# A change to a kernel

A Trainium2 kernel in raw Bass. Each change is traced through the code before it is run; then its result is given, and at the end why.

## The inputs

From the reference program:

~~~python
D_MODEL = 1024
BATCH = 1
SEQ = 2048
DEPTH = 1
SSM_HEADS = 16
SSM_HEAD_DIM = 64
SSM_INNER = SSM_HEADS * SSM_HEAD_DIM
SSM_GROUPS = 4
SSM_HEADS_PER_GROUP = SSM_HEADS // SSM_GROUPS
SSM_STATE = 128
SSM_CONV = 4
SSM_CHUNK = 128
SSM_CONV_DIM = SSM_INNER + 2 * SSM_GROUPS * SSM_STATE
ATTN_HEAD_DIM = 64
ATTN_SLOTS = 8
ATTN_PATTERNS = ((128, 1), (512, 4), (2048, 16))
ATTN_GROUPS = len(ATTN_PATTERNS)
ATTN_Q_WIDTH = ATTN_GROUPS * ATTN_SLOTS * ATTN_HEAD_DIM
ATTN_KV_WIDTH = ATTN_SLOTS * ATTN_HEAD_DIM
ATTN_BLOCK = 128
SC_WIDTH = 512
SC_CONV = 3
N_BRANCH = 3
NORM_EPS = 1e-6
SPLITS = (
    SSM_INNER,
    SSM_CONV_DIM,
    SSM_HEADS,
    ATTN_Q_WIDTH,
    ATTN_KV_WIDTH,
    ATTN_KV_WIDTH,
    ATTN_KV_WIDTH,
    SC_WIDTH,
    SC_WIDTH,
    SC_WIDTH,
    SC_WIDTH,
    N_BRANCH * D_MODEL,
)
IN_WIDTH = sum(SPLITS)
SPLIT_OFFSETS = tuple(int(o) for o in np.cumsum(SPLITS)[:-1])
kernel_name = "hybrid_ssd_dilated_attn_shortconv"
def setup_inputs(seed: int = 0) -> dict:
    key = jax.random.key(seed)
    ks = jax.random.split(key, 16)
    def nrm(k, shape, scale):
        return jax.random.normal(k, shape, jnp.float32) * scale
    x = nrm(ks[0], (BATCH, SEQ, D_MODEL), 1.0)
    norm_pre = 1.0 + nrm(ks[1], (DEPTH, D_MODEL), 0.05)
    norm_post = 1.0 + nrm(ks[2], (DEPTH, D_MODEL), 0.05)
    w_in = nrm(ks[3], (DEPTH, D_MODEL, IN_WIDTH), D_MODEL ** -0.5)
    ssm_conv_w = nrm(ks[4], (DEPTH, SSM_CONV, SSM_CONV_DIM), SSM_CONV ** -0.5)
    ssm_conv_b = nrm(ks[5], (DEPTH, SSM_CONV_DIM), 0.01)
    dt0 = jnp.exp(jax.random.uniform(ks[6], (DEPTH, SSM_HEADS), jnp.float32,
                                     math.log(1e-3), math.log(1e-1)))
    dt_bias = dt0 + jnp.log(-jnp.expm1(-dt0))
    a_log = jnp.log(jax.random.uniform(ks[7], (DEPTH, SSM_HEADS), jnp.float32, 1.0, 16.0))
    d_skip = 1.0 + nrm(ks[8], (DEPTH, SSM_HEADS), 0.05)
    ssm_norm = 1.0 + nrm(ks[9], (DEPTH, SSM_INNER), 0.05)
    sc_conv_w = nrm(ks[10], (DEPTH, SC_CONV, SC_WIDTH), SC_CONV ** -0.5)
    p_ssm = nrm(ks[11], (DEPTH, SSM_INNER, D_MODEL), SSM_INNER ** -0.5)
    p_attn = nrm(ks[12], (DEPTH, ATTN_KV_WIDTH, D_MODEL), ATTN_KV_WIDTH ** -0.5)
    p_sc = nrm(ks[13], (DEPTH, SC_WIDTH, D_MODEL), SC_WIDTH ** -0.5)
    w_out = nrm(ks[14], (DEPTH, D_MODEL, D_MODEL), D_MODEL ** -0.5)
    return {"x": x, "norm_pre": norm_pre, "norm_post": norm_post, "w_in": w_in,
            "ssm_conv_w": ssm_conv_w, "ssm_conv_b": ssm_conv_b, "dt_bias": dt_bias,
            "a_log": a_log, "d_skip": d_skip, "ssm_norm": ssm_norm, "sc_conv_w": sc_conv_w,
            "p_ssm": p_ssm, "p_attn": p_attn, "p_sc": p_sc, "w_out": w_out}
def setup_inputs(seed=0):
    import zlib
    import numpy as np
    out = dict(_drawn_inputs(seed))
    spreads = {}
    factors = {'ssm_conv_b': 6.037, 'd_skip': 9.164}
    for name, (base, spread) in spreads.items():
        noise = np.random.default_rng([zlib.crc32(name.encode()), seed]).standard_normal(out[name].shape)
        drawn = base * np.exp(spread * noise) if base else spread * noise
        out[name] = __import__('jax').numpy.asarray(drawn.astype(out[name].dtype))
    for name, factor in factors.items():
        out[name] = (out[name] * factor).astype(out[name].dtype)
    return out
~~~

## The kernel

This version passes the check below. Parts that the changes do not touch are left out, as marked.

~~~python
import itertools
from contextlib import ExitStack
import concourse.bass as bass
from concourse import mybir
F32 = mybir.dt.float32
F32R = mybir.dt.float32r
ALU = mybir.AluOpType
ACT = mybir.ActivationFunctionType
P = 128
SEQ, DM = 2048, 1024
KC = DM // P
TILES = SEQ // P
# ... lines 13 to 16 left out
HALF = SEQ // 2
# ... lines 18 to 81 left out
    first = {"z": C_Z, "xbc": C_XBC, "q": C_Q, "k": C_Q + 3 * KV, "v": C_Q + 4 * KV, "g": C_G, "gates": C_MERGE}[kind]
# ... lines 83 to 100 left out
def projection_stage(nc, w, d, kept, wt, v, v_all, ident, eps, spare, keep, last_stored):
    BPREP, TSTEP, DT, CHAIN = 1, 9, (41, 44), 46
    with ExitStack() as stack:
# ... lines 104 to 195 left out
        with nc.Block() as block:
            @block.sync
            def _(sp):
# ... lines 199 to 203 left out
                def store_set(u):
# ... lines 205 to 215 left out
                    elif kind == "v":
# ... lines 217 to 221 left out
                    elif kind == "sc":
# ... lines 223 to 335 left out
            def _(pool):
# ... lines 337 to 342 left out
                def lo(u, k):
                    pool.wait_ge(hi_made, PRODUCTS * (u - 1) + k + 1)
                    tt(w_lo[:, k], weight(u, k), w_hi[:, k], ALU.subtract).then_inc(w_made, 1)
                def add_sums(u):
# ... lines 347 to 350 left out
                    tt(sums[:, 1], sums[:, 0], a11, ALU.subtract).then_inc(sums_made, 1)
                    tt(sums[:, 2], a21, a11, ALU.subtract).then_inc(sums_made, 1)
                    pool.wait_ge(sums_made, 4 * u + 2)
                    tt(sums[:, 3], a12, sums[:, 1], ALU.subtract).then_inc(sums_made, 1)
                def first_set():
                    a11, a12, a21, a22 = (raw[m][:, 4 * k:4 * k + 4].rearrange("p c n -> p (c n)")
                                          for m in range(2) for k in range(2))
                    def split(k):
                        pool.tensor_copy(w_hi[:, k], weight(0, k)).then_inc(first_hi, 1)
                        pool.wait_ge(first_hi, k + 1)
                        tt(w_lo[:, k], weight(0, k), w_hi[:, k], ALU.subtract).then_inc(w_made, 1)
# ... lines 362 to 366 left out
                    tt(sums[:, 1], sums[:, 0], a11, ALU.subtract).then_inc(sums_made, 1)
# ... lines 368 to 370 left out
                    tt(sums[:, 2], a21, a11, ALU.subtract).then_inc(sums_made, 1)
# ... lines 372 to 374 left out
                    tt(sums[:, 3], a12, sums[:, 1], ALU.subtract).then_inc(sums_made, 1)
# ... lines 376 to 379 left out
                    tt(op_flat(5, 1), b_raw[B22], op_flat(5, 0), ALU.subtract).then_inc(op_ready[5], 1)
# ... lines 381 to 398 left out
                tt(flat_lo, raw[1].rearrange("p c n -> p (c n)"), flat_hi, ALU.subtract).then_inc(unit_made, 1)
# ... lines 400 to 495 left out
            def _(act):
# ... lines 497 to 543 left out
                def finish(u, m):
# ... lines 545 to 549 left out
                    elif kind == "v":
# ... lines 551 to 553 left out
                    elif kind == "xbc":
# ... lines 555 to 557 left out
                    elif kind == "sc" and i % 2 and m == 0:
# ... lines 559 to 624 left out
            def _(dve):
# ... lines 626 to 633 left out
                def lo_of(k, of, use):
                    dve.wait_ge(op_hi[k], use)
                    tt(op_flat(k, 1), of, op_flat(k, 0).bitcast(F32), ALU.subtract).then_inc(op_ready[k], 1)
# ... lines 637 to 650 left out
                for c in range(4):
                    stt(part(B11, c), acc[:, c], w_pre[:, c:c + 1], part(B11, c), ALU.mult, ALU.subtract).then_inc(t_made, 1)
                for c in range(4):
                    dve.wait_ge(ev_act, 5 + c)
                    dve.wait_ge(t_made, c + 1)
                    stt(acc[:, CV + c], acc[:, CV + c], w_pre[:, CV + c:CV + c + 1], part(B11, c), ALU.mult, ALU.subtract
                        ).then_inc(t_made, 1)
                dve.wait_ge(t2_hi, 4)
                tt(op_flat(1, 1), t2_raw, op_flat(1, 0).bitcast(F32), ALU.subtract).then_inc(op_ready[1], 1)
                dve.wait_ge(ev_act, 12)
                tt(b_raw[B12], b_raw[B12], b_raw[B22], ALU.subtract).then_inc(t_made, 1)
# ... lines 662 to 665 left out
                tt(b_raw[B21], b_raw[B21], t2_raw, ALU.subtract).then_inc(t_made, 1)
# ... lines 667 to 687 left out
                def finish(u):
# ... lines 689 to 693 left out
                    elif kind == "sc" and i % 2 == 0:
# ... lines 695 to 710 left out
                    elif kind == "sc":
# ... lines 712 to 718 left out
                for u in range(NSETS):
# ... lines 720 to 732 left out
                    if TSTEP <= u < TSTEP + 4:
# ... lines 734 to 736 left out
                        tt(part(B11), part(B12), part(B11), ALU.subtract).then_inc(tb_made, 1)
                        tt(part(B12), part(B12), part(B22), ALU.subtract).then_inc(tb_made, 1)
                        dve.wait_ge(tb_made, 4 * c + 2)
                        tt(part(B22), part(B22), part(B11), ALU.subtract).then_inc(tb_made, 1)
                        dve.wait_ge(tb_made, 4 * c + 3)
                        tt(part(B21), part(B21), part(B22), ALU.subtract).then_inc(tb_made, 1)
# ... lines 743 to 771 left out
                    elif (kind, i) == ("xbc", 0):
# ... lines 773 to 777 left out
                    if u == 2:
# ... lines 779 to 784 left out
                        tt(dt_w[:, :KC, HEADS:], dt_raw[:], dt_w[:, :KC, :HEADS].bitcast(F32), ALU.subtract
                           ).then_inc(dtw_made, 1)
                        dve.wait_ge(dtw_made, 3)
                        tt(dt_w[:, KC:, HEADS:], dt_sum[:], dt_w[:, KC:, :HEADS].bitcast(F32), ALU.subtract
# ... lines 789 to 838 left out
                    if u == NSETS - 1:
                        dve.wait_ge(b12_hi, 1)
                        tt(op_flat(1, 1), op_flat(1, 1).bitcast(F32), op_flat(1, 0).bitcast(F32), ALU.subtract
                           ).then_inc(b12_made, 1)
                    if u == CHAIN + 1:
# ... lines 844 to 846 left out
                        tt(t0, ps_last, v["cs"], ALU.subtract).then_inc(chain_dve, 1)
# ... lines 848 to 853 left out
def ssd_gates_stage(nc, w, d, h, wt, v, ident, eps, spare, keep, first):
    PAIRS, UNITS, ITEMS = TILES // 2, 3 * DM // P, 6
# ... lines 856 to 859 left out
    with ExitStack() as stack:
# ... lines 861 to 912 left out
        with nc.Block() as block:
# ... lines 914 to 965 left out
            def _(pool):
                def split(u, slot):
# ... lines 968 to 971 left out
                    pool.tensor_tensor(w_lo[:, slot], raw[:, 0], w_hi[:, slot], ALU.subtract).then_inc(w_made, 1)
                def chunks(i, last):
                    for k in range(2):
# ... lines 975 to 990 left out
                        elif not last:
# ... lines 992 to 1141 left out
            def _(dve):
# ... lines 1143 to 1147 left out
                dve.tensor_tensor(w_lo[:, 1], raw[:, 0], w_hi[:, 1].bitcast(F32), ALU.subtract).then_inc(w_made, 1)
# ... lines 1149 to 1194 left out
def load_first_block(sp, w, d, raw, y_lo, loaded, part):
    if part < 2:
        for c in range(4 * part, 4 * part + 4):
            sp.dma_start(y_lo[c].bitcast(F32), d["y_ssm"][c, :, :HALF]).then_inc(loaded, 16)
# ... lines 1199 to 1208 left out
FIRST_Y, FIRST_W, W_AHEAD, W_SPLIT = 4, 12, 5, 3
# ... lines 1210 to 1212 left out
def attention_stage(nc, w, d, ident, raw, y_lo, work, spare, first, split, att_all, handed, att_stored):
# ... lines 1214 to 1225 left out
    with ExitStack() as stack:
# ... lines 1227 to 1267 left out
        def evacuate(eng, rows, copy, duo):
# ... lines 1269 to 1274 left out
            elif width(g, b + 1) == 2 * P:
# ... lines 1276 to 1280 left out
        with nc.Block() as block:
            @block.sync
            def _(sp):
# ... lines 1284 to 1291 left out
                def load_v(pair, g):
# ... lines 1293 to 1300 left out
                    elif g == 1:
# ... lines 1302 to 1333 left out
                for i in range(PAIRS):
                    for g in range(3):
# ... lines 1336 to 1339 left out
                        if g == 0 and i + 1 < PAIRS:
# ... lines 1341 to 1344 left out
                            load_first_block(sp, w, d, raw, y_lo, next_loaded, i)
# ... lines 1346 to 1349 left out
            def _(pool):
# ... lines 1351 to 1364 left out
                pool.tensor_tensor(next_w_lo, raw[:, :FIRST_W], next_w_hi.bitcast(F32), ALU.subtract).then_inc(handed["w"], 1)
                for c in range(FIRST_Y):
                    pool.wait_ge(handed["y_hi"], c + 1)
                    pool.tensor_tensor(y_lo[c], y_lo[c].bitcast(F32), first_y_hi(spare, c).bitcast(F32), ALU.subtract
# ... lines 1369 to 1430 left out
            def _(act):
# ... lines 1432 to 1440 left out
                for x in range(QUADS + 1):
                    for half in range(2):
                        if x:
                            evacuate(act, 0, copy, 2 * x - 2 + half)
                        if x < QUADS:
                            exponential(4 * x + 2 * half)
                            exponential(4 * x + 2 * half + 1)
                    if x == W_AT:
                        act.wait_ge(next_loaded, 160)
                        copy(next_w_hi, raw[:, :FIRST_W]).then_inc(handed["w_hi"], 1)
                    if x in y_at:
                        c = y_at[x]
                        act.wait_ge(s_made, NS * (PAIRS - 1) + NB * (c // 2 + 1))
                        copy(first_y_hi(spare, c), y_lo[c].bitcast(F32)).then_inc(handed["y_hi"], 1)
            @block.vector
            def _(dve):
                for g in range(3):
                    dve.sem_inc(stored[g], 16 * stores[g])
                flat = lambda ap: ap.rearrange("p a k -> p (a k)")
                bands = [flat(band_runs[:]), flat(band[:]), flat(band[:])]
                def mask(j):
                    pair, (g, b) = j // NS, steps[j % NS]
                    if b == 0:
                        dve.wait_ge(stored[g], 16 * stores[g] * (pair + 1))
                    if j >= 4:
                        dve.wait_ge(exped, j - 3)
                    dve.wait_ge(s_made, j // 2 * 2 + 2)
                    n = width(g, b)
                    for sl in range(2):
                        last = dve.tensor_tensor_reduce(
                            out=scores[:, j % 4, sl, 2 * P - n:], in0=score_of(j, sl)[:, 2 * P - n:],
                            in1=bands[g][:, 2 * P - n:], scale=-HDIM ** -0.5, scalar=-NEG, op0=ALU.add, op1=ALU.min,
                            accum_out=att[g][:, b, 2 * OUT_W + sl:2 * OUT_W + sl + 1])
                    last.then_inc(masked, 1)
                def take(duo):
                    _, g, b = place(duo)
                    dve.wait_ge(o_made, duo + 1)
                    dve.tensor_copy(att[g][:, b:b + 2, :2 * OUT_W].rearrange("p b (s q) -> p b s q", q=OUT_W),
                                    ps_o[:, duo % 2].rearrange("p (b s) q -> p b s q", s=2)[:, :, :, :OUT_W]
                                    ).then_inc(o_taken, 1)
                dve.wait_ge(band_turn, 5)
                for x in range(QUADS + 2):
                    if x < QUADS:
                        mask(4 * x)
                        mask(4 * x + 1)
                    if 1 <= x <= QUADS:
                        evacuate(dve, 1, dve.tensor_copy, 2 * x - 2)
                    if x < QUADS:
                        mask(4 * x + 2)
                        mask(4 * x + 3)
                    if x >= 2:
                        take(2 * x - 4)
# ... lines 1493 to 1499 stand in the diff
    NM, UNITS, LATE, FULL, SECOND, SSM_N = DM // P, 20, 4, 8, 12, 8
    with ExitStack() as stack:
        s = Scope(nc, stack)
        y_hi_of_rest, y_lo_of_rest = s.sb("b_yhi", [P, 12, HALF], F32R), s.sb("b_ylo", [P, 8, HALF], F32R)
        y_hi = [first_y_hi(spare, c) for c in range(FIRST_Y)] + [y_hi_of_rest[:, c] for c in range(12)]
        w_hi, w_lo = (x[:].rearrange("p k (c n) -> p k c n", n=P) for x in split_keys)
        att = att_all[:, :N_ATT].rearrange("p (t g a q) -> p t g a q", t=2, g=3, q=PAIR + 4)
        g_t = att_all[:, N_ATT:N_ATT + N_GT].rearrange("p (q t) -> p q t", t=2 * P)
        flat = work[:].rearrange("p k t -> p (k t)")
        gate = flat[:, :3 * HALF].rearrange("p (b t) -> p b t", b=3)
        total = [flat[:, 3 * HALF:], total_odd[:]]
        top = s.sb("b_top", [P, 2, SLOTS])
        low = s.sb("b_low", [P, 2, 3, SLOTS])
        ex = s.sb("b_ex", [P, 2, 3, SLOTS])
        den = s.sb("b_den", [P, 2, SLOTS])
        ps = s.ps("b_ps", [P, KV // P, 2 * P])
        y_lo = y_lo_of_ssd + [y_lo_of_rest[:, c] for c in range(8)]
        y_raw = [lo.bitcast(F32) for lo in y_lo]
        sc_raw = {FIRST_SC + c: first_sc(work, c) for c in range(4)}
        ow_hi, ow_raw, m_raw, m_hi, m_lo = output_buffers(raw, work, spare, split_keys, att_all)
        att_loaded, g_loaded, low_made, ex_made, step, ex_scaled, part_made, part2_made, o_half, o_made, ya_hi_made = (
            s.sem("b_" + n) for n in ("att_loaded", "g_loaded", "low_r", "ex_r", "step", "exs_r", "part_r", "part2_r",
                                      "ohalf_r", "o_r", "yahi_r"))
        y_loaded = s.sems("b_y_loaded", 8)
        gate_loaded, gate_made, acc_made = (s.sems("b_" + n, 3) for n in ("gate_loaded", "gate_r", "acc_r"))
        partial_loaded, raw_loaded = s.sems("b_partial_loaded", 2), handed["raw_loaded"]
        w_hi_made, w_made, y_hi_made, y0_made = (handed[n] for n in ("w_hi", "w", "y_hi", "y0"))
        y1_made, share_made = s.sem("b_y1_r"), s.sem("b_share_r")
        w_first_hi, w_first_made = s.sem("b_wfirst_hi"), s.sem("b_wfirst_r")
        turned = s.sem("b_turned")
        gated = s.sem("b_gated")
        ya_made = s.sem("b_ya_r")
        y_stored = s.sem("b_y_stored")
        summed = s.sem("b_summed")
        acc_taken = s.sems("b_acc_taken", 3)
        late_loaded = s.sems("b_late_loaded", 4)
        o1_half, o1_made = s.sem("b_o1half_r"), s.sem("b_o1_r")
        def halves(t, g):
            return att[:, t, g, :, 1:1 + PAIR].rearrange("p a (s q) -> p a s q", q=HDIM)
        def share(t, g):
            return ex[:, t, g].rearrange("p (a s) -> p a s", s=2).unsqueeze(3).to_broadcast([P, SLOTS // 2, 2, HDIM])
        def chunks_of(u):
            return slice(0, 12) if u < LATE else slice(12, 16) if u < FULL else slice(0, 16)
        def raw_of(u, at):
            turn = 4 * (u - LATE + 1) % 16 if LATE <= u < FULL else 0
            return raw[:, turn - 4:turn] if turn else raw[:, at]
        def lanes(u, k):
            return [(0, 0), (1, 1)] if u < LATE else [(k, 2)] if u < FULL else [(0, 0), (1, 1), (2, 2)]
        def raw_count(u, part):
# ... lines 1549 to 1551 left out
        with nc.Block() as block:
            @block.sync
            def _(sp):
                def load_weights(first, u, branches=None):
                    m = u - (0 if first == 0 else LATE if first < SECOND else SECOND)
                    for br, (_, p, at, n) in enumerate(BRANCHES):
                        if branches is not None and br not in branches:
                            continue
                        if chunks_of(first).start <= at < chunks_of(first).stop:
                            sp.wait_ge(w_made, LATE if first == LATE else LATE + 2 + br if branches is not None else u)
                            to = raw_of(u if first == LATE else 0, slice(at, at + n))
                            sp.dma_start(to, w[p][0, :, bass.ds(m * P, P)].rearrange("(c p) n -> p c n", p=P)
                                         ).then_inc(late_loaded[u - LATE] if first == LATE else raw_loaded[at > 0], 16)
                def load_gate(lane, br, m, half):
                    block_of = (0, 2, 1)[br]
                    sp.dma_start(gate[:, lane], d["gates"][bass.ds(NM * block_of + m, 1), :, half * HALF:(half + 1) * HALF
                                                           ].rearrange("o p t -> p (o t)")).then_inc(gate_loaded[lane], 16)
                def load_y(br):
                    y, _, at, n = BRANCHES[br]
                    for c in range(n):
                        sp.dma_start(y_raw[at + c], d[y][c, :, HALF:]).then_inc(y_loaded[(at + c) // 2], 16)
                def total_of(m, half):
                    return d["merged"][bass.ds(m, 1), :, half * HALF:(half + 1) * HALF].rearrange("o p t -> p (o t)")
                def load_att(pair):
                    if pair:
                        sp.wait_ge(o_made, pair)
                        sp.wait_ge(o1_made, pair)
                    for g in (0, 2, 1):
                        if g == 1:
                            sp.wait_ge(turned, pair + 1)
                        sp.dma_start(att[:, :, g].rearrange("p t a q -> p t (a q)"),
                                     d["att"][g, pair * 2 * P:(pair + 1) * 2 * P].rearrange("(t p) a q -> p t (a q)", p=P)
                                     ).then_inc(att_loaded, 16)
                def load_late(u):
                    k = u % 2
                    sp.wait_ge(summed, max(u, LATE + 1))
                    load_gate(k, 2, u - LATE, 0)
                    sp.wait_ge(stored[k], 16 * (u // 2) + 16)
                    sp.dma_start(total[k], total_of(u - LATE, 0)).then_inc(partial_loaded[k], 16)
                for g, stores in enumerate((1, PATTERNS[1][1], 1)):
                    sp.wait_ge(att_stored[g], 16 * stores * (SLOTS // 2 + 1))
                load_att(0)
                for u in range(SECOND):
                    k = u % 2
                    merging = u < LATE or u >= FULL
                    pair = u if u < LATE else u - LATE
                    m = u if u < LATE else u - LATE
                    if u == LATE:
                        load_late(u)
                    if LATE <= u < FULL - 1:
                        load_late(u + 1)
                    for lane, br in lanes(u, k) if merging else ():
                        if u == 0:
                            sp.wait_ge(y0_made, FIRST_SC + lane + 1)
                        sp.wait_ge(summed, u + 1 if u < LATE else max(9, 2 * u - (7 if lane == 2 else 8)))
# ... lines 1607 to 1615 stand in the diff
                    ahead = {LATE - 2: range(LATE, FULL), LATE - 1: (), LATE: (), LATE + 1: (), LATE + 2: ()}
                    if u in (LATE, LATE + 1):
                        load_weights(FULL, FULL, (0,) if u == LATE else (1, 2))
                    for v in ahead.get(u, (u + 2,)):
                        load_weights(next(x for x in (SECOND, FULL, LATE, 0) if v >= x), v)
                    if u == SECOND - 1:
                        sp.wait_ge(acc_made[0], SECOND - 2)
                        load_y(0)
                    if u >= FULL:
                        sp.wait_ge(gated, pair + 2)
                        sp.dma_start(d["y_attn"][:, :, pair * 2 * P:(pair + 1) * 2 * P].rearrange("b p t -> p b t"), g_t
                                     ).then_inc(y_stored, 16)
                    if u < LATE:
                        load_att(u + 1)
                    elif FULL <= u < SECOND - 1:
                        load_att(pair + 1)
                    elif u == SECOND - 1:
                        sp.wait_ge(acc_made[1], SECOND - 2)
                        load_y(1)
                        sp.wait_ge(acc_made[2], SECOND - FULL)
                        sp.wait_ge(y_stored, 16 * 4 + 16)
                        load_y(2)
                    sp.wait_ge(summed, u + 2 if u < FULL else 2 * u - 5)
                    sp.dma_start(total_of(m, 0), total[k]).then_inc(stored[k], 16)
                def second_half(i, last):
                    for k in range(2):
                        u = SECOND + 2 * i + k
                        for lane, br in lanes(SECOND, k):
                            sp.wait_ge(summed, 2 * u - (7 if lane == 2 else 8))
                            load_gate(lane, br, 2 * i + k, 1)
                        if not last:
                            load_weights(SECOND, u + 2)
                        elif k:
                            sp.wait_ge(w_made, UNITS)
                            for c in range(W_SPLIT, W_AHEAD):
                                sp.dma_start(ow_raw[c], w["w_out"][0, c * P:(c + 1) * P, :]).then_inc(out_ahead[1 + c], 16)
                            break
                        sp.wait_ge(summed, 2 * u - 5)
                        sp.dma_start(total_of(2 * i + k, 1), total[k]).then_inc(stored[k], 16)
                with sp.Fori(0, NM // 2 - 1) as i:
                    second_half(i, False)
                for k in range(2):
                    sp.wait_ge(stored[k], 16 * (SECOND // 2) + 16)
                sp.wait_ge(y_stored, 16 * (SECOND - FULL) + 16)
                sp.dma_start(g_t.rearrange("p q t -> p (q t)").rearrange("p (b n) -> p b n", n=P),
                             d["merged"][:, :, :P].rearrange("b p t -> p b t")).then_inc(out_ahead[0], 16)
                sp.wait_ge(turned, SECOND - FULL + LATE + 1)
                for c in range(W_SPLIT):
                    sp.dma_start(ow_raw[c], w["w_out"][0, c * P:(c + 1) * P, :]).then_inc(out_ahead[1 + c], 16)
                second_half(NM // 2 - 1, True)
            @block.gpsimd
            def _(pool):
                pool.sem_inc(ya_made, 1)
                pool.sem_inc(w_first_made, 1)
                tt = pool.tensor_tensor
                def split(u, k, at):
                    if at.start == 0:
                        first = slice(0, SSM_N)
                        pool.wait_ge(w_first_hi, whole_unit(u) + 1 if isinstance(u, int) else u - 3)
                        tt(w_lo[:, k, first], raw[:, first], w_hi[:, k, first].bitcast(F32), ALU.subtract
                           ).then_inc(w_first_made, 1)
                        at = slice(SSM_N, at.stop)
                    pool.wait_ge(w_hi_made, u + 1)
                    tt(w_lo[:, k, at], raw_of(u if at.start == 12 else 0, at), w_hi[:, k, at].bitcast(F32), ALU.subtract
                       ).then_inc(w_made, 1)
                def weigh(pair):
                    window = lambda g: halves(0, g)
                    pool.wait_ge(ex_scaled, pair + 1)
                    tt(halves(0, 2), halves(0, 2), share(0, 2), ALU.mult).then_inc(part2_made, 1)
                    pool.wait_ge(part_made, 2 * pair + 1)
                    tt(window(0), window(0), window(1), ALU.add).then_inc(o_half, 1)
                    pool.wait_ge(o_half, pair + 1)
                    pool.wait_ge(part2_made, pair + 1)
# ... lines 1689 to 1694 stand in the diff
                        at = slice(u * 2 * P, (u + 1) * 2 * P)
                        pool.wait_ge(ya_hi_made, u + 1)
                        tt(y_lo_of_rest[:, 4:, at], g_t, y_hi_of_rest[:, 8:, at].bitcast(F32), ALU.subtract
                           ).then_inc(ya_made, 1)
                split(SECOND + 1, 1, chunks_of(SECOND))
                with pool.Fori(SECOND // 2 + 1, UNITS // 2) as i:
                    for k in range(2):
                        split(2 * i + k, k, chunks_of(SECOND))
            @block.scalar
            def _(act):
                for k in range(2):
                    act.sem_inc(stored[k], 16)
                act.sem_inc(y_stored, 16)
                act.sem_inc(w_first_hi, 1)
                copy = lambda to, of: act.activation(to, of, ACT.Copy)
                def hi_of_y(chunks):
                    for c in chunks:
                        act.wait_ge(y_loaded[c // 2], 32)
                        copy(y_hi[c], y_raw[c]).then_inc(y_hi_made, 1)
                def split(u, k, at, raw_at):
                    if isinstance(u, int) and LATE <= u < FULL:
                        act.wait_ge(late_loaded[u - LATE], 16)
                    else:
                        act.wait_ge(raw_loaded[0], raw_at[0])
                    v = u - 2
                    if not isinstance(u, int) or v >= FULL:
                        act.wait_ge(acc_made[2], v - FULL + 1)
                    elif v >= LATE:
                        act.wait_ge(acc_made[v % 2], v // 2 + 3)
                    elif v >= 0:
                        act.wait_ge(acc_made[1], v + 1)
                    if at.start == 0:
                        first = slice(0, SSM_N)
                        copy(w_hi[:, k, first], raw[:, first]).then_inc(w_first_hi, 1)
                        act.wait_ge(raw_loaded[1], raw_at[1])
                        at = slice(SSM_N, at.stop)
                    copy(w_hi[:, k, at], raw_of(u if at.start == 12 else 0, at)).then_inc(w_hi_made, 1)
                def shares_of_windows(pair):
                    act.wait_ge(low_made, pair + 1)
                    act.activation(ex[:], low[:], ACT.Exp, scale=-1.0).then_inc(ex_made, 1)
                def scale_windows(pair):
                    act.wait_ge(ex_scaled, pair + 1)
                    for g in (1, 2):
                        for a in range(SLOTS // 2):
                            for h in range(2):
                                part = att[:, 1, g, a, 1 + h * HDIM:1 + (h + 1) * HDIM]
                                last = act.activation(part, part, ACT.Copy, scale=ex[:, 1, g, 2 * a + h:2 * a + h + 1])
                    last.then_inc(share_made, 1)
                def gates(u, use):
                    for lane, _ in use:
                        n = use_of(lane, u)
                        act.wait_ge(gate_loaded[lane], 16 * n + 16)
                        act.activation(gate[:, lane], gate[:, lane], ACT.Sigmoid).then_inc(gate_made[lane], 1)
                for c in range(FIRST_Y, SSM_N):
                    copy(y_hi[c], y_raw[c]).then_inc(y_hi_made, 1)
                for u in range(SECOND):
                    split(u + 1, (u + 1) % 2, chunks_of(u + 1), [raw_count(u + 1, part) for part in range(2)])
                    if u == 0:
                        act.wait_ge(handed["sc_loaded"], 64)
                        for c in sc_raw:
                            copy(y_hi[c], sc_raw[c]).then_inc(y_hi_made, 1)
                    if u < LATE or u > FULL:
                        shares_of_windows(u if u < LATE else u - LATE)
                        scale_windows(u if u < LATE else u - LATE)
                    elif u == FULL - 1:
                        shares_of_windows(LATE)
                    gates(u, lanes(u, u % 2))
                    if u == FULL - 1:
                        scale_windows(LATE)
                act.wait_ge(acc_made[0], SECOND - 2)
                hi_of_y(range(SSM_N))
                act.wait_ge(acc_made[1], SECOND - 2)
                hi_of_y(range(SSM_N, 12))
                act.wait_ge(acc_made[2], SECOND - FULL)
                hi_of_y(range(12, 16))
                with act.Fori(0, NM // 2 - 1) as i:
                    for k in range(2):
                        u = SECOND + 2 * i + k
                        split(u + 1, 1 - k, chunks_of(SECOND), [16 * u - 48, 32 * u - 144])
                        gates(u, lanes(SECOND, k))
                split(UNITS - 1, 1, chunks_of(SECOND), [raw_count(UNITS - 1, part) for part in range(2)])
                for u in range(UNITS - 2, UNITS):
                    gates(u, lanes(SECOND, 0))
                act.wait_ge(out_ahead[0], 16)
                act.wait_ge(acc_made[0], UNITS - 2)
                copy(m_hi[:, 0], m_raw[0]).then_inc(parts["m_hi"], 1)
                for c in range(W_SPLIT):
                    act.wait_ge(out_ahead[1 + c], 16)
                    copy(ow_hi[c], ow_raw[c]).then_inc(parts["w_hi"], 1)
            @block.tensor
            def _(pe):
                pe.sem_inc(turned, 1)
                def products(u, k, first):
                    if first != LATE:
                        pe.wait_ge(w_first_made, u + 1 if first < LATE else u - 3)
                    for lane, br in lanes(first, k):
                        _, _, at, n = BRANCHES[br]
                        if at:
                            pe.wait_ge(w_made, u + 1)
                        pe.wait_ge(acc_taken[lane], use_of(lane, u, first) + 1)
# ... lines 1795 to 1802 stand in the diff
                            pe.matmul(to, w_hi[:, k, c], y_hi[c][:, span], start=c == at, stop=False)
                            pe.matmul(to, w_hi[:, k, c], y_lo[c][:, span], start=False, stop=False)
                            last = pe.matmul(to, w_lo[:, k, c], y_hi[c][:, span], start=False, stop=c == at + n - 1)
                        last.then_inc(acc_made[lane], 1)
                        if first in (0, FULL) and lane == 1:
                            pair = u if first == 0 else u - LATE
                            pe.wait_ge(o_made, pair + 1)
                            pe.wait_ge(o1_made, pair + 1)
                            pe.wait_ge(gated, pair + 1)
                            for q in range(KV // P):
                                for x in range(2):
                                    last = pe.transpose(ps[:, q, x * P:(x + 1) * P], att[:, x, 1, q, 1:1 + PAIR], ident[:])
                            last.then_inc(turned, 1)
                for first, end in ((0, LATE), (LATE, FULL), (FULL, SECOND), (SECOND, UNITS)):
                    with pe.Fori(0, (end - first) // 2) as i:
                        for k in range(2):
                            products(first + 2 * i + k, k, first)
            @block.vector
            def _(dve):
                dve.sem_inc(gated, 1)
                dve.sem_inc(summed, 1)
                for lane in range(3):
                    dve.sem_inc(acc_taken[lane], 1)
                tt = dve.tensor_tensor
                def weigh(pair):
                    of = lambda g, at: att[:, :, g, :, 2 * OUT_W + at:2 * OUT_W + at + 2]
                    sums = lambda t: att[:, t, :, :, 0:2 * OUT_W:2 * OUT_W - 1]
                    slots = lambda ap: ap.rearrange("p t (a s) -> p t a s", s=2)
                    windows = lambda ap: ap.rearrange("p g (a s) -> p g a s", s=2)
                    dve.wait_ge(att_loaded, 48 * (pair + 1))
                    tt(slots(top[:]), of(0, 0), of(1, 0), ALU.min).then_inc(step, 1)
                    dve.wait_ge(step, 5 * pair + 1)
                    tt(slots(top[:]), slots(top[:]), of(2, 0), ALU.min).then_inc(step, 1)
                    dve.wait_ge(step, 5 * pair + 2)
                    for t in range(2):
                        last = tt(windows(low[:, t]), att[:, t, :, :, 2 * OUT_W:2 * OUT_W + 2], windows(
                            top[:, t].unsqueeze(1).to_broadcast([P, 3, SLOTS])), ALU.subtract)
                    last.then_inc(low_made, 1)
                    dve.wait_ge(ex_made, pair + 1)
                    for t in range(2):
                        last = tt(windows(low[:, t]), windows(ex[:, t]), sums(t), ALU.mult)
                    last.then_inc(step, 1)
                    dve.wait_ge(step, 5 * pair + 3)
                    dve.tensor_reduce(den[:], low[:].rearrange("p t g s -> p t s g"), mybir.AxisListType.X, ALU.add
                                      ).then_inc(step, 1)
                    dve.wait_ge(step, 5 * pair + 4)
                    dve.reciprocal(den[:], den[:]).then_inc(step, 1)
                    dve.wait_ge(step, 5 * pair + 5)
                    tt(ex[:], ex[:], den[:].unsqueeze(2).to_broadcast([P, 2, 3, SLOTS]), ALU.mult).then_inc(ex_scaled, 1)
                def add_windows(pair):
                    dve.wait_ge(ex_scaled, pair + 1)
                    for t in range(2):
                        for g in range(2 - t):
                            last = tt(halves(t, g), halves(t, g), share(t, g), ALU.mult)
                        last.then_inc(part_made, 1)
                    window = lambda g: halves(1, g)
                    dve.wait_ge(part_made, 2 * pair + 2)
                    dve.wait_ge(share_made, pair + 1)
                    tt(window(0), window(0), window(1), ALU.add).then_inc(o1_half, 1)
                    dve.wait_ge(o1_half, pair + 1)
                    tt(halves(1, 1), window(0), window(2), ALU.add).then_inc(o1_made, 1)
                def gate_attention(pair):
                    dve.wait_ge(turned, pair + 2)
                    dve.wait_ge(g_loaded, 16 * (pair + 1))
                    tt(g_t, ps[:], g_t, ALU.mult).then_inc(gated, 1)
                    if pair < 4:
                        dve.wait_ge(gated, pair + 2)
                        dve.tensor_copy(y_hi_of_rest[:, 8:, pair * 2 * P:(pair + 1) * 2 * P], g_t).then_inc(ya_hi_made, 1)
                def gate_lane(lane, n):
                    dve.wait_ge(acc_made[lane], n + 1)
                    dve.wait_ge(gate_made[lane], n + 1)
                    tt(gate[:, lane], acc[:, lane], gate[:, lane], ALU.mult).then_inc(acc_taken[lane], 1)
                def add_first(n, k, use):
                    dve.wait_ge(stored[k], 16 * use + 16)
                    dve.wait_ge(acc_taken[0], n + 2)
                    dve.wait_ge(acc_taken[1], n + 2)
                    tt(total[k], gate[:, 0], gate[:, 1], ALU.add).then_inc(summed, 1)
                def add_attention(k, lane, n):
                    dve.wait_ge(acc_taken[lane], n + 2)
                    tt(total[k], total[k], gate[:, lane], ALU.add).then_inc(summed, 1)
                def lo_of_y(chunks, base, made):
                    for c in chunks:
                        dve.wait_ge(y_hi_made, base + c + 1)
                        tt(y_lo[c], y_raw[c] if base else sc_raw.get(c, y_raw[c]), y_hi[c].bitcast(F32), ALU.subtract
                           ).then_inc(made, 1)
                for u in range(SECOND):
# ... lines 1889 to 1895 stand in the diff
                        add_windows(pair)
                    if not merging:
                        n = use_of(k, u)
                        if u == FULL - 1:
                            weigh(LATE)
                        gate_lane(k, n)
                        dve.wait_ge(partial_loaded[k], 16 * ((u - LATE) // 2 + 1))
                        add_attention(k, k, n)
                        continue
                    gate_lane(0, use_of(0, u))
                    gate_attention(pair)
                    gate_lane(1, use_of(1, u))
                    add_first(use_of(1, u), k, u // 2)
                    if u == SECOND - 1:
                        lo_of_y(range(SSM_N), 12, y1_made)
                    if u >= FULL:
                        gate_lane(2, use_of(2, u))
                        dve.wait_ge(summed, 2 * u - 6)
                        add_attention(k, 2, use_of(2, u))
                lo_of_y(range(SSM_N, 16), 12, y1_made)
                def second_unit(i, k):
                    u = SECOND + 2 * i + k
                    for lane in range(2):
                        gate_lane(lane, use_of(lane, u))
                    add_first(use_of(1, u), k, SECOND // 2 + i)
                    gate_lane(2, use_of(2, u))
                    dve.wait_ge(summed, 2 * u - 6)
                    add_attention(k, 2, use_of(2, u))
                def lo_of_w(c):
                    dve.wait_ge(parts["w_hi"], c + 1)
                    tt(y_lo[c], ow_raw[c], ow_hi[c].bitcast(F32), ALU.subtract).then_inc(parts["w"], 1)
                with dve.Fori(0, NM // 2 - 1) as i:
                    for k in range(2):
                        second_unit(i, k)
                second_unit(NM // 2 - 1, 0)
                u = UNITS - 1
                gate_lane(0, use_of(0, u))
                dve.wait_ge(parts["m_hi"], 1)
                tt(m_lo[:, 0], m_raw[0], m_hi[:, 0].bitcast(F32), ALU.subtract).then_inc(parts["m"], 1)
                lo_of_w(0)
                gate_lane(1, use_of(1, u))
                add_first(use_of(1, u), 1, UNITS // 2 - 1)
                for c in range(1, W_SPLIT):
                    lo_of_w(c)
def use_of(lane, u, first=None):
    first = first if first is not None else u if isinstance(u, int) else 12
    return u if first < 4 else 4 + (u - 4) // 2 if first < 8 else u - 8 if lane == 2 else u - 2
def output_buffers(raw, work, spare, split, att_all):
    w_hi = [split[c // 4][:].rearrange("p k (c n) -> p (k c) n", n=DM)[:, c % 4] for c in range(KC)]
# ... lines 1945 to 1950 left out
def output_stage(nc, w, d, out, eps, raw, y_lo, work, spare, split, att_all, total_odd, b_acc, total_stored, out_ahead,
                 parts):
    with ExitStack() as stack:
        s = Scope(nc, stack)
        w_hi, w_raw, m_raw, m_hi, m_lo = output_buffers(raw, work, spare, split, att_all)
        w_lo = y_lo
# ... lines 1957 to 1972 left out
        with nc.Block() as block:
# ... lines 1974 to 2048 left out
            def _(dve):
# ... lines 2050 to 2052 left out
                def lo(c, k):
                    dve.wait_ge(m_hi_made, c + 1)
                    dve.tensor_tensor(m_lo[:, k], m_raw[k], m_hi[:, k].bitcast(F32), ALU.subtract).then_inc(m_made, 1)
# ... lines 2056 to 2068 left out
                for c in range(W_SPLIT, KC):
                    dve.wait_ge(w_hi_made, c + 1)
                    dve.tensor_tensor(w_lo[c], w_raw[c], w_hi[c].bitcast(F32), ALU.subtract).then_inc(w_made, 1)
# ... lines 2072 to 2079 left out
def build(nc, w, out):
# ... lines 2081 to 2090 left out
    with ExitStack() as stack:
# ... lines 2092 to 2097 left out
        first = {n: s.sem("first_" + n + "_loaded") for n in ("k", "q0", "q1")}
# ... lines 2099 to 2111 left out
        with ExitStack() as inner:
            k = Scope(nc, inner)
            raw = k.sb("b_raw", [P, 16, P])
            y_lo = k.sb("b_ylo_ssd", [P, 8, HALF], F32R)
            y_lo = [y_lo[:, c] for c in range(8)]
            split = [k.sb("key_hi", [P, 2, SEQ], F32R), k.sb("key_lo", [P, 2, SEQ], F32R)]
            att_all = k.sb("att_all", [P, 2 * TILES * (PAIR + 4)])
            handed = {n: k.sem("handed_" + n) for n in ("w_hi", "w", "y_hi", "y0", "sc_loaded")}
# ... lines 2120 to 2123 left out
            attention_stage(nc, w, d, ident, raw, y_lo, work, spare, first, split, att_all, handed, att_stored)
            acc = k.ps("b_acc", [P, 3, HALF])
            parts = {n: k.sem("first_parts_" + n) for n in ("m_hi", "m", "w_hi", "w")}
            merge_branches_stage(nc, w, d, ident, raw, y_lo, work, spare, split, att_all, total_odd, acc, handed,
                                 att_stored, stored, out_ahead, parts)
            output_stage(nc, w, d, out, eps, raw, y_lo, work, spare, split, att_all, total_odd, acc, stored, out_ahead,
# ... lines 2130 to 2142 left out
~~~

## The check

Each version is built for the chip and then run in the instruction-level simulator with its race detector on. The run must end, and the outputs must be finite and agree with the reference within bounds. A version can fail by a data race, a semaphore race, a deadlock, NaN or inf, wrong values, a read of memory that it has not written, or a refusal by the build. The simulator fills memory that was never written with NaN and refuses most reads of bytes that still belong to an earlier tile.

## Change 1, to the kernel above

~~~diff
--- before.py
+++ after.py
@@ -1493,7 +1493,7 @@
                         take(2 * x - 3)
                     if 1 <= x <= QUADS:
                         evacuate(dve, 1, dve.tensor_copy, 2 * x - 1)
-FIRST_SC = 8
+FIRST_SC, POOL_SC = 8, 10
 BRANCHES = [("y_ssm", "p_ssm", 0, 8), ("y_sc", "p_sc", 8, 4), ("y_attn", "p_attn", 12, 4)]
 def merge_branches_stage(nc, w, d, ident, raw, y_lo_of_ssd, work, spare, split_keys, att_all, total_odd, acc,
                          handed, att_stored, stored, out_ahead, parts):
@@ -1607,9 +1607,9 @@
                         load_gate(lane, br, m, 0)
                     if merging:
                         if u < LATE:
-                            sp.wait_ge(ya_made, pair + 1)
+                            sp.wait_ge(ya_made, pair + 1 + (12 - POOL_SC if pair else 0))
                         else:
-                            sp.wait_ge(ya_made, LATE + 1)
+                            sp.wait_ge(ya_made, LATE + 1 + 12 - POOL_SC)
                             sp.wait_ge(y_stored, 16 * (u - FULL) + 16)
                         sp.dma_start(g_t, d["g"][:, :, pair * 2 * P:(pair + 1) * 2 * P].rearrange("b p t -> p b t")
                                      ).then_inc(g_loaded, 16)
@@ -1689,6 +1689,10 @@
                     tt(halves(0, 1), window(0), window(2), ALU.add).then_inc(o_made, 1)
                 for u in range(SECOND):
                     split(u + 1, (u + 1) % 2, chunks_of(u + 1))
+                    if u == 0:
+                        for c in range(POOL_SC, 12):
+                            pool.wait_ge(y_hi_made, c + 1)
+                            tt(y_lo[c], sc_raw[c], y_hi[c].bitcast(F32), ALU.subtract).then_inc(ya_made, 1)
                     if u < LATE or u >= FULL:
                         weigh(u if u < LATE else u - LATE)
                     if u < LATE:
@@ -1795,8 +1799,10 @@
                         steps = [(c, t) for c in range(at, at + n) for t in range(2)]
                         for c, t in sorted(steps, key=lambda x: x[1]) if first == LATE else steps:
                             if first == LATE and c == at:
-                                pe.wait_ge(ya_made, 2 * t + 3)
-                            if first in (0, SECOND) and t == 0:
+                                pe.wait_ge(ya_made, 2 * t + 3 + 12 - POOL_SC)
+                            if first == 0 and t == 0 and POOL_SC <= c < 12:
+                                pe.wait_ge(ya_made, c - POOL_SC + 2)
+                            elif first in (0, SECOND) and t == 0:
                                 pe.wait_ge(y1_made if first else y0_made, c + 1)
                             span = slice(t * BANK, (t + 1) * BANK)
                             to = acc[:, lane, span]
@@ -1889,7 +1895,7 @@
                     k = u % 2
                     merging, pair = u < LATE or u >= FULL, u if u < LATE else u - LATE
                     if u == 0:
-                        lo_of_y(range(FIRST_Y, 12), 0, y0_made)
+                        lo_of_y(range(FIRST_Y, POOL_SC), 0, y0_made)
                     if merging:
                         if u != FULL:
                             weigh(pair)
~~~

### Trace

1. The diff, in order.
 - Hunk 1: new constant `POOL_SC = 10`.
 - Hunk 2: SP's waits on `ya_made` before the `g_t` load go up by 2, except at pair 0.
 - Hunk 3: at u == 0 Pool computes `y_lo[10]` and `y_lo[11]` from `sc_raw` and `y_hi`, after `split(1)`, each incrementing `ya_made`.
 - Hunk 4: PE's LATE waits on `ya_made` go up by 2. For first == 0, chunks 10 and 11 wait on `ya_made` instead of `y0_made`.
 - Hunk 5: DVE's first `lo_of_y` covers 4 to 9 instead of 4 to 11.

2. Final counts. `ya_made` starts with `pool.sem_inc(ya_made, 1)`, giving 1. Chunk 10 gives 2, chunk 11 gives 3, and pairs 0 to 3 give 4, 5, 6, 7. All increments are Pool's and are in program order. `y0_made` formerly reached 12, since PE waited `c + 1` up to c = 11. It now ends at 10. Waits on `y0_made` that remain are SP's `FIRST_SC + lane + 1`, which is 9 and 10 for lanes 0 and 1, and PE's `c + 1` for c up to 9, at most 10. None asks for 11 or 12, so no wait is stranded.

3. SP's waits on `ya_made`.
 - Pair 0 waits 1, met by the initial increment as before.
 - Pair 1 waits 1 + 1 + 2 = 4, which is pair 0's `tt(y_lo_of_rest[:, 4:, at], g_t, ...)`. That is the reader of `g_t` that the load must follow.
 - Pair 2 waits 5 and pair 3 waits 6.
 - From FULL on the wait is `LATE + 1 + 2` = 7, the last pair's increment.
 Could pair 0's omitted +2 matter? Its load writes only `g_t`, inside `att_all`, which the two new instructions do not touch. They read `work` through `sc_raw`. Nothing is lost.

4. PE's waits at LATE. t = 0 reads columns 0 to 511 of `y_lo[12..15]`, which pairs 0 and 1 write (256 columns each). The required count is 5, and `2 * 0 + 3 + 2` = 5. t = 1 requires pairs 2 and 3, count 7, and the formula gives 7. Exact.

5. PE's waits for first == 0, lane 1, chunks 8 to 11. Chunks 8 and 9 wait `y0_made` 9 and 10. Chunk 10 waits `ya_made` 2 and chunk 11 waits 3. Could 2 be met by something other than chunk 10's write? The increments before it are only the initial one, so 2 is chunk 10. The chunk 11 increment follows it in Pool's queue. PE also reads `y_hi[10]`, written by Activation. Pool waits `y_hi_made` at `c + 1` = 11 before its subtraction, so Pool's increment carries that order on to PE. For t = 1 the same instruction has already covered the full HALF columns. On trips u = 1 to 3 the constants are already met, and `y_lo[10]` has not been rewritten.

6. What overwrites `sc_raw[10]` and `sc_raw[11]`? `first_sc` is not printed. The gate waits (`y0_made` 9 before lane 0, 10 before lane 1) fit chunk 8 + c lying in the c-th HALF of `work`. Then `sc_raw[10]` is `gate[:, 2]` and `sc_raw[11]` is `total[0]`. Formerly DVE both read `sc_raw[11]` and wrote `total[0]`. Now Pool reads while DVE writes, so an order across engines is needed.
 At u = 0 DVE's `add_first` waits `acc_taken[1]` at n + 2 = 2. That increment comes from `gate_lane(1, 0)`, which waits `acc_made[1]` ≥ 1. PE's matmuls for it follow `pe.wait_ge(ya_made, 3)`, and 3 is the completion of Pool's chunk 11. The chain Pool, PE, DVE closes the write-after-read on `total[0]`.
 `gate[:, 2]` is first loaded at u = FULL, behind `summed` ≥ 9, far later on the same chain.

7. Gate lanes 0 and 1 at u = 0 overwrite the storage of `sc_raw[8]` and `sc_raw[9]`. DVE still reads those and increments `y0_made` to 9 and 10; Activation's reads precede through `y_hi_made`. Unaffected by Pool.

8. Reuse of `y_lo[10]` and `y_lo[11]` for the second half. `load_y(1)` writes `y_raw[8..11]` after `sp.wait_ge(acc_made[1], SECOND - 2)`, count 10, so PE has finished reading. PE's reads followed Pool's writes. The later DVE `lo_of_y(..., 12, y1_made)` follows Activation's `hi_of_y`, which waits on `y_loaded`. Chunk 12 to 15 writes by Pool use `y_lo_of_rest[:, 4:]`, while chunks 10 and 11 are indices 2 and 3, so they are disjoint.

9. Does a cycle arise? Pool at u = 0 first runs `split(1, 1, ...)`, needing `w_first_hi` and `w_hi_made` ≥ 2 from Activation's `split(1)`. Activation then waits `sc_loaded` ≥ 64 and copies chunks 8 to 11, bringing `y_hi_made` to 12. Neither waits on Pool's new work, on PE's lane 1 of unit 0, or on DVE. For `split(1)`, v = -1, so no `acc_made` wait applies. Its `raw_loaded` count comes from `raw_count`, left out; the load of unit 1 is not among SP's loads here (SP at u = 0 loads unit 2, waiting `w_made` ≥ 2), so it lies in an earlier stage not shown. PE's new wait therefore depends on `split(1)` finishing, and unit 1's load would be circular only if it needed unit 0's lane 1 product. No line in this stage makes it do so.
 SP at u = 0 needs `y0_made` 10: DVE's chunk 9 needs `y_hi_made` 10. That holds. `load_weights` of unit 2 needs `w_made` 2, given by `split(1)`, ahead of the new instructions.

10. `weigh(0)` on Pool now starts after two more subtractions. It waits `ex_scaled` 1 from DVE, whose own chain is `low_made`, `ex_made`, `step`. None of these needs Pool. PE's transposes wait `o_made` 1 after lane 1's matmuls, and Pool reaches it without PE. `gate_attention(0)` waits `turned` 2, then Pool's pair 0 waits `ya_hi_made` 1. That is an acyclic sequence.

11. Legality. `pool.tensor_tensor` reads SBUF `sc_raw[c]` and `y_hi[c].bitcast(F32)` and writes F32R `y_lo[c]`, all in SBUF. The Trainium skill's GPSIMD page bars PSUM, and none is involved. That page also warns that consecutive Pool instructions do not order the Q7 cores. The neighbours are `split(1)`, touching `raw` and `w_lo`, and `weigh(0)`, touching `att`, so no bytes are shared. The two subtractions are mutually disjoint. No allocation grows.

12. Values: the same subtraction on the same operands as DVE performed, in fp32. Chunks 0 to 9 keep their former makers. `sc_raw[c]` equals what `sc_raw.get(c, y_raw[c])` gave for 10 and 11.

13. Weighing. The counts on `ya_made` agree everywhere (4 to 7 for the pairs, 5 and 7 at LATE), and no `y0_made` wait exceeds 10. The riskiest new access is Pool's read of `sc_raw[11]` against DVE's write of `total[0]`. It is closed by `pe.wait_ge(ya_made, c - POOL_SC + 2)` through `acc_made[1]` and `acc_taken[1]`. What stays unseen is the layout in `first_sc` and the load of unit 1. The forecast is that the version passes.

Verdict before the run: it passes the check (chance of passing: 90 in 100).

### Result

The version passed the check. It also gave the right result on a Trainium2 chip.

## Why change 1 passed

A near version failed with a data race:

~~~text
RaceCondition: Single-core race (core 0)
WRITE(att_all) without proper synchronization with prior op READ(att_all) which is Pool instruction #986, but this WRITE is only synchronized with Pool instructions through #985. The current op is SDMA packets on HWDGE queue of SP (qSPDynamicHW) engines 0,1,2,3,4,5,6,7,8,9,10,11,12,13,14,15 (#585 on engine 0).
Prior Instruction I-22443 :  PL TensorTensor wait:S[b_yahi_r]>=1 out=[dt.float32r@b_ylo_set+4096:[[8192, 128], [1024, 4], [1, 256]]] in=[dt.float32@att_all_set+3168:[[4224, 128], [1, 1024]], dt.float32@b_yhi_set+8192:[[12288, 128], [1024, 4], [1, 256]]] op=AluOpType.subtract  update:S[b_ya_r]++1
[cut]
~~~

From that version to this one:

~~~diff
--- before.py
+++ after.py
@@ -1608,7 +1608,7 @@
                     if merging:
                         if u < LATE:
-                            sp.wait_ge(ya_made, pair + 1)
+                            sp.wait_ge(ya_made, pair + 1 + (12 - POOL_SC if pair else 0))
                         else:
-                            sp.wait_ge(ya_made, LATE + 1)
+                            sp.wait_ge(ya_made, LATE + 1 + 12 - POOL_SC)
                             sp.wait_ge(y_stored, 16 * (u - FULL) + 16)
                         sp.dma_start(g_t, d["g"][:, :, pair * 2 * P:(pair + 1) * 2 * P].rearrange("b p t -> p b t")
~~~

`ya_made` guards reuse of `g_t`, and the change adds two increments to it. Pool starts it at 1; chunks 10 and 11 bring it to 2 and 3, and pairs 0 to 3 to 4, 5, 6 and 7. The place most easily broken is SP's load of the next `g_t` while Pool still reads the old one in `tt(y_lo_of_rest[:, 4:, at], g_t, ...)`. The wait `pair + 1 + (12 - POOL_SC if pair else 0)` asks 4 for pair 1, exactly pair 0's increment; from FULL on it asks 7.

The near version kept `pair + 1`, so pair 1 asked only 2, which chunk 10 already gives. Its message names Pool #986, a subtraction waiting `S[b_yahi_r]>=1`, reading `att_all` and updating `b_ya_r`: pair 0's read of `g_t`. The racing SP write is likely pair 1's `g_t` load, since the message does not print it. Coverage through #985 fits `load_att(1)`, which waits `o_made` 1, the Pool increment just before that read.

The rule comes from the code: a wait on a shared counter must be at least the count reached by the protected read. The message confirms it. PE's shifted waits, 2 and 3 for chunks 10 and 11 and 5 and 7 at LATE, match the same count.

The trace in hindsight. The forecast was right. Step 3 decided it: pair 1 waits 4, pair 0's own increment. The near version's race shows the danger step 3 tested. Step 6 assumed the layout of `first_sc`, and step 9 could not see where unit 1's weights are loaded. The pass settles for this version that neither gives a race or a hang in the simulator. The right result on the chip is reported for this version only; the near version on the chip was not run.

To carry over. When instructions are added that increment a semaphore already guarding a buffer, recount every wait on it, across all engines, and match each to the increment of the exact read or write it protects.
